# A change to a kernel

A Trainium2 kernel in Tile. Each change is traced through the code before it is run; then its result is given, and at the end why.

## The inputs

From the reference program:

~~~python
D_MODEL = 2048
BATCH = 1
SEQ = 256
DEPTH = 2
GRID_W = 64
HEAD_DIM = 128
MIX_WIDTH = D_MODEL
EPS = 1e-6
A_WIDTH = MIX_WIDTH // 2
A_GROUPS = 8
A_GROUP_DIM = A_WIDTH // A_GROUPS
CHUNK = 128
B_WIDTH = MIX_WIDTH - A_WIDTH
HYENA_ORDER = 2
HYENA_EMB = 33
HYENA_BANDS = (HYENA_EMB - 1) // 2
HYENA_FFN = 64
HYENA_TARGET = 1e-2
HYENA_FAST = 0.3
HYENA_SLOW = 1.5
AB_IN = 2 * A_WIDTH + (HYENA_ORDER + 1) * B_WIDTH
C_WIDTH = MIX_WIDTH // 2
C_HEADS = C_WIDTH // HEAD_DIM
NA_KH = 8
NA_KW = 16
D_WIDTH = MIX_WIDTH - C_WIDTH
D_HEADS = 8
D_HALF = D_WIDTH // (2 * D_HEADS)
Q_BLOCK = 128
ROPE_THETA = 10000.0
CD_IN = 3 * C_WIDTH + 3 * D_WIDTH
D_FF = 256 * ((8 * D_MODEL // 3 + 255) // 256)
N_EVEN = (DEPTH + 1) // 2
N_ODD = DEPTH // 2
kernel_name = 'hybrid_gmlp_hyena_natten_diffattn_encoder'
_first_inputs = setup_inputs
~~~

The reference program's inputs, by name, type and shape:

~~~text
x: float32 [1, 256, 2048]
norm_mix: float32 [2, 2048]
norm_ffn: float32 [2, 2048]
w_out: float32 [2, 2048, 2048]
ffn_up: float32 [2, 2048, 11264]
ffn_conv_w: float32 [2, 3, 11264]
ffn_conv_b: float32 [2, 11264]
ffn_down: float32 [2, 5632, 2048]
final_norm: float32 [2048]
ab_w_in: float32 [1, 2048, 5120]
a_vnorm: float32 [1, 1024]
a_ws: float32 [1, 8, 128, 128]
a_bs: float32 [1, 8, 128]
b_conv_w: float32 [1, 3, 3072]
b_conv_b: float32 [1, 3072]
b_filt_w1: float32 [1, 33, 64]
b_filt_b1: float32 [1, 64]
b_filt_w2: float32 [1, 64, 64]
b_filt_b2: float32 [1, 64]
b_filt_w3: float32 [1, 64, 4096]
b_filt_freq: float32 [1, 2, 64]
b_skip: float32 [1, 2, 1024]
cd_w_in: float32 [1, 2048, 6144]
c_rpb: float32 [1, 8, 15, 31]
d_lambda: float32 [1, 4, 64]
d_subln: float32 [1, 128]
~~~

## The kernel

This version passes the check below.

~~~python
import math
from collections import deque
from contextlib import ExitStack
import numpy as np
import concourse.bass as bass
import concourse.tile as tile
from concourse import mybir
from concourse.masks import make_identity
from concourse._compat import with_exitstack
F32 = mybir.dt.float32
BF16 = mybir.dt.bfloat16
F32R = mybir.dt.float32r
AF = mybir.ActivationFunctionType
ALU = mybir.AluOpType
AX = mybir.AxisListType
PSUM = bass.MemoryType.PSUM
P = 128
T = 256
NT = 2
D = 2048
NB = 512
KT = D // P
FF = 5632
EPS = 1e-6
AW = 1024
HALF = 512
MAGIC = 12582912.0
TWO_PI = 2.0 * math.pi
C1 = 6.28125
C2 = float(np.float32(TWO_PI - C1) - np.float32(0))
C2 = float((np.float32(C2).view(np.int32) & np.int32(-4096)).view(np.float32))
C3 = TWO_PI - C1 - C2
PI_LIM = 3.1415925
LAM_INIT = 0.8 - 0.6 * math.exp(-0.3 * 1)
FFN_HALVES = [(0, 6), (6, 11)]
OUT_PARTS = [(0, 12), (12, 4)]
N_RAW = 4
N_SPLIT = 4
CK = 2
LEAD_DMA = 6
LEAD_SPLIT = 2
LC_WAIT = 4
WARM = 16
X_AFTER = 5
TAIL = 3
def bc(ap, pos, n):
    u = ap.unsqueeze(pos)
    shape = list(u.shape)
    shape[pos] = n
    return u.to_broadcast(shape)
@with_exitstack
def trunk(ctx: ExitStack, tc: tile.TileContext, A, out, dbg=None):
    nc = tc.nc
    ACT, DVE, PE, POOL = nc.scalar, nc.vector, nc.tensor, nc.gpsimd
    cp = ctx.enter_context(tc.tile_pool(name="cp", bufs=1))
    wp = ctx.enter_context(tc.tile_pool(name="wp", bufs=1))
    ep = ctx.enter_context(tc.tile_pool(name="ep", bufs=1))
    ps = ctx.enter_context(tc.tile_pool(name="ps", bufs=1, space=PSUM))
    uid = [0]
    def nm(s):
        uid[0] += 1
        return f"{s}{uid[0]}"
    def acc_tile():
        return ps.tile([P, NB], F32, tag="acc", name=nm("acc"), bufs=4)
    def tp_tile():
        return ps.tile([P, NB], F32, tag="tp", name=nm("tp"), bufs=4)
    def dump(key, ap):
        if dbg is not None and key in dbg:
            nc.gpsimd.dma_start(dbg[key], ap)
    chunks = []
    def plan(w, k0, nk, c0):
        for k in range(k0, k0 + nk, CK):
            chunks.append((w, k, c0))
    def plan_block(w, c0):
        plan(w, 0, KT, c0)
    w_in = [A["ab_w_in"], A["cd_w_in"]]
    IN0 = [AW, AW + NB, 0, NB]
    for h in range(2):
        IN0 += [2048 + s * 1024 + h * HALF for s in range(3)]
    IN1 = []
    for base in (0, 3072):
        for g in range(2):
            IN1 += [base + s * 1024 + g * NB for s in (2, 0, 1)]
    for layer, cols in enumerate((IN0, IN1)):
        for c0 in cols:
            plan_block(w_in[layer], c0)
        for k0, nk in OUT_PARTS:
            for n in range(4):
                plan(A["w_out"][layer], k0, nk, n * NB)
        for b0, b1 in FFN_HALVES:
            for b in range(b0, b1):
                plan_block(A["ffn_up"][layer], b * NB)
                plan_block(A["ffn_up"][layer], FF + b * NB)
            for n in range(4):
                plan(A["ffn_down"][layer], 4 * b0, 4 * (b1 - b0), n * NB)
    raws, splits = {}, {}
    st = {"dma": 0, "split": 0, "use": 0}
    def issue_dma(i):
        w, k, c0 = chunks[i]
        r = wp.tile([P, CK, NB], F32, tag="raw", name=nm("raw"), bufs=N_RAW)
        for c in range(CK if i == 0 else 1):
            cs = slice(c, c + 1 if i == 0 else CK)
            nc.sync.dma_start(r[:, cs], w[k // CK, c0 // NB][:, cs])
        raws[i] = r
        if X_AFTER <= i < X_AFTER + 4:
            load_x(i - X_AFTER)
    def issue_split(i):
        r = raws.pop(i)
        pool, kind, bufs = (wp, "", N_SPLIT) if i < len(chunks) - TAIL else (st["fin"], "x", TAIL)
        wh = pool.tile([P, CK, NB], F32R, tag="wh" + kind, name=nm("wh"), bufs=bufs)
        wl = pool.tile([P, CK, NB], F32R, tag="wl" + kind, name=nm("wl"), bufs=bufs)
        for c in range(CK if i == 0 else 1):
            cs = slice(c, c + 1 if i == 0 else CK)
            cpy = ACT.copy(wh[:, cs], r[:, cs])
            if i < 2:
                tc.keep_in_program_order(cpy)
            DVE.tensor_tensor(wl[:, cs], r[:, cs], wh[:, cs].bitcast(F32), ALU.subtract)
        splits[i] = (wh, wl)
    def feed(i):
        with tc.high_priority():
            while st["dma"] < min(len(chunks), i + LEAD_DMA):
                issue_dma(st["dma"])
                st["dma"] += 1
            while st["split"] < min(len(chunks), i + LEAD_SPLIT):
                issue_split(st["split"])
                st["split"] += 1
    soon, later = deque(), deque()
    BLOCKED = object()
    def step(q):
        for task in list(q):
            try:
                if next(task) is not BLOCKED:
                    return True
            except StopIteration:
                q.remove(task)
                return True
        return False
    def between():
        for _ in range(len(soon)):
            step(soon)
        if later:
            step(later)
    def settle():
        while soon or later:
            between()
    def gemm(xs, w, k0, c0, first_done=None):
        accs = [acc_tile() for _ in range(NT)]
        n = len(xs)
        held = []
        def products(j, wh, wl, t):
            ts_ = slice(t * P, (t + 1) * P)
            for q in range(CK):
                xh, xl = xs[j + q]()
                first, last = j + q == 0, j + q == n - 1
                PE.matmul(accs[t], lhsT=xh[:, ts_], rhs=wh[:, q], start=first, stop=False)
                PE.matmul(accs[t], lhsT=xh[:, ts_], rhs=wl[:, q], start=False, stop=False)
                mm = PE.matmul(accs[t], lhsT=xl[:, ts_], rhs=wh[:, q], start=False, stop=last)
            return mm
        for j in range(0, n, CK):
            i = st["use"]
            st["use"] += 1
            feed(i)
            assert chunks[i][1:] == (k0 + j, c0), (chunks[i], k0, j, c0)
            wh, wl = splits.pop(i)
            mm = products(j, wh, wl, 0)
            if i >= len(chunks) - TAIL:
                held.append((j, wh, wl))
                continue
            mm = products(j, wh, wl, 1)
            with tc.issue_after(mm.ins):
                if j + CK < n:
                    between()
                elif later:
                    step(later)
        if held:
            first_done(accs[0])
            for h in held:
                products(*h, 1)
        return accs
    class Parts:
        def __init__(self, h, l):
            self.h, self.l, self.done = h, l, set()
        def tile(self, k):
            def get():
                assert k in self.done, k
                return self.h[:, k], self.l[:, k]
            return get
        def tiles(self, n):
            return [self.tile(k) for k in range(n)]
        def wrote(self, k, n=1):
            self.done.update(range(k, k + n))
    def mm3(o, ah, al, bh, bl, start, stop):
        PE.matmul(o, lhsT=ah, rhs=bh, start=start, stop=False)
        PE.matmul(o, lhsT=ah, rhs=bl, start=False, stop=False)
        PE.matmul(o, lhsT=al, rhs=bh, start=False, stop=stop)
    def split_to(hi, lo, src):
        ACT.copy(hi, src)
        DVE.tensor_tensor(lo, src, hi.bitcast(F32), ALU.subtract)
    x_sb = cp.tile([P, NT, D], F32, tag="x", name="x_sb")
    def load_x(n):
        nc.sync.dma_start(
            x_sb[:, :, n * NB:(n + 1) * NB],
            A["x"][:, n * NB:(n + 1) * NB].rearrange("(t p) c -> p t c", p=P))
    gains = cp.tile([P, 4, KT], F32, tag="gains", name="gains")
    ident = cp.tile([P, P], F32, tag="ident", name="ident")
    make_identity(nc, ident)
    nhalf = cp.tile([P, 16], F32, tag="nhalf", name="nhalf")
    POOL.memset(nhalf, -0.5)
    ones = cp.tile([P, 1], F32, tag="ones", name="ones")
    POOL.memset(ones, 1.0)
    hth = cp.tile([P, KT, T], F32R, tag="hth", name="hth")
    htl = cp.tile([P, KT, T], F32R, tag="htl", name="htl")
    def rsqrt_to(dst, ssq, n, width):
        m = ep.tile([P, width], F32, tag="rsq", name=nm("rsq"), bufs=2)
        DVE.tensor_scalar(m, ssq, 1.0 / n, EPS, op0=ALU.mult, op1=ALU.add)
        return POOL.tensor_tensor(dst, m, nhalf[:, :width], ALU.pow)
    def e_tile():
        return ep.tile([P, NB], F32, tag="e", name=nm("e"), bufs=3)
    def junk_tile():
        return ep.tile([P, NB], BF16, tag="junk", name=nm("junk"), bufs=1)
    def split_x(n, xt, ks):
        for k in ks:
            kt = 4 * n + k
            g = gains[:, 0, kt:kt + 1]
            hi = ACT.activation(hth[:, kt], xt[:, k], AF.Copy, scale=g)
            if n == 0:
                tc.keep_in_program_order(hi)
            DVE.scalar_tensor_tensor(htl[:, kt], xt[:, k], g, hth[:, kt].bitcast(F32),
                                     op0=ALU.mult, op1=ALU.subtract)
            n0.h.wrote(kt)
        return hi
    class Norm:
        def __init__(self, gi):
            self.gi = gi
            self.ss = ep.tile([P, NT, 4], F32, tag="ss", name=nm("ss"), bufs=2)
            self.h = Parts(hth, htl)
        def squares(self, n, ts=range(NT)):
            for t in ts:
                ACT.activation(junk_tile(), x_sb[:, t, n * NB:(n + 1) * NB], AF.Square,
                               accum_out=self.ss[:, t, n:n + 1])
        def turn(self, n):
            for j in range(2):
                tp = tp_tile().rearrange("p (k t) -> p k t", k=2)
                tp = [tp[:, 0], tp[:, 1]]
                for q in range(2):
                    kt = 4 * n + 2 * j + q
                    for t in range(NT):
                        PE.transpose(tp[q][:, t * P:(t + 1) * P],
                                     x_sb[:, t, kt * P:(kt + 1) * P], ident)
                for q in range(2):
                    kt = 4 * n + 2 * j + q
                    g = gains[:, self.gi, kt:kt + 1]
                    ACT.activation(hth[:, kt], tp[q], AF.Copy, scale=g)
                    DVE.scalar_tensor_tensor(htl[:, kt], tp[q], g, hth[:, kt].bitcast(F32),
                                             op0=ALU.mult, op1=ALU.subtract)
                    self.h.wrote(kt)
        def turn_soon(self, n):
            def run():
                self.turn(n)
                yield
            soon.append(run())
        def finish(self):
            s = ep.tile([P, NT], F32, tag="ssum", name=nm("ssum"), bufs=2)
            DVE.tensor_reduce(s, self.ss, AX.X, ALU.add)
            self.rs = ep.tile([P, NT], F32, tag="rs", name=nm("rs"), bufs=2)
            return rsqrt_to(self.rs, s, D, NT)
    def add_residual(accs, n, ts=range(NT)):
        for t in ts:
            xs = x_sb[:, t, n * NB:(n + 1) * NB]
            DVE.tensor_tensor(xs, accs[t], xs, ALU.add)
    def evac(accs, rs):
        es = []
        for t in range(NT):
            e = e_tile()
            ACT.activation(e, accs[t], AF.Copy, scale=rs[:, t:t + 1])
            es.append(e)
        return es
    def transposed(es):
        tps = []
        for j in range(2):
            tp = tp_tile().rearrange("p (k t) -> p k t", k=2)
            for q in range(2):
                f = 2 * j + q
                for t in range(NT):
                    PE.transpose(tp[:, q, t * P:(t + 1) * P], es[t][:, f * P:(f + 1) * P], ident)
            tps.append(tp)
        return tps
    def dwconv(es, cw, base, dst):
        tps = transposed(es)
        for f in range(4):
            tp = tps[f // 2][:, f % 2]
            w = cw[:, base + f]
            d = dst[:, f]
            ACT.activation(d, tp, AF.Identity, bias=w[:, 3:4], scale=w[:, 1:2])
            DVE.scalar_tensor_tensor(d[:, 1:T], tp[:, 0:T - 1], w[:, 0:1], d[:, 1:T],
                                     op0=ALU.mult, op1=ALU.add)
            DVE.scalar_tensor_tensor(d[:, 0:T - 1], tp[:, 1:T], w[:, 2:3], d[:, 0:T - 1],
                                     op0=ALU.mult, op1=ALU.add)
    def mixed(mix, k):
        def get():
            while mix[k // 4] is None or k % 4 not in mix[k // 4].done:
                between()
            return mix[k // 4].tile(k % 4)()
        return get
    def out_proj(layer, mix, norm):
        for part, (k0, nk) in enumerate(OUT_PARTS):
            xs = [mixed(mix, k) for k in range(k0, k0 + nk)]
            for n in range(4):
                accs = gemm(xs, A["w_out"][layer], k0, n * NB)
                add_residual(accs, n)
                if part == 1:
                    norm.squares(n)
                    norm.turn_soon(n)
    def ffn(layer, pre, norm, each, ending=None):
        with tc.tile_pool(name=f"ffn{layer}", bufs=1) as fp:
            g = Parts(fp.tile([P, 24, T], F32R, tag="gth", name=nm("gth")),
                      fp.tile([P, 24, T], F32R, tag="gtl", name=nm("gtl")))
            cw = fp.tile([P, 2 * FF // P, 4], F32, tag="cw", name=nm("cw"))
            nc.gpsimd.dma_start(cw, A["ffn_conv"][layer])
            pair = []
            def glu(es, s, c0, k):
                d = fp.tile([P, 4, T], F32, tag=f"cv{s}", name=nm("cv"), bufs=2)
                dwconv(es, cw, c0 // P, d)
                pair.append(d)
                if s == 0:
                    ACT.activation(d, d, AF.Silu)
                else:
                    gt, vt = pair
                    pair.clear()
                    DVE.tensor_tensor(gt, gt, vt, ALU.mult)
                    split_to(g.h[:, k:k + 4], g.l[:, k:k + 4], gt)
                    g.wrote(k, 4)
                yield
            for part, (b0, b1) in enumerate(FFN_HALVES):
                g.done.clear()
                for b in range(b0, b1):
                    for s in range(2):
                        c0 = s * FF + b * NB
                        accs = gemm(pre.h.tiles(KT), A["ffn_up"][layer], 0, c0)
                        if part == 0 and b == 0 and s == 0:
                            pre.finish()
                        soon.append(glu(evac(accs, pre.rs), s, c0, 4 * (b - b0)))
                for n in range(4):
                    end = ending if part == 1 and n == 3 else None
                    accs = gemm(g.tiles(4 * (b1 - b0)), A["ffn_down"][layer], 4 * b0, n * NB,
                                end and (lambda acc: end([acc], 0)))
                    if end:
                        end(accs, 1)
                        continue
                    add_residual(accs, n)
                    if part == 1:
                        norm.squares(n)
                        each(n)
            settle()
    def layer0(pre, norm):
        with ExitStack() as es_:
            mp = es_.enter_context(tc.tile_pool(name="mix0", bufs=1))
            def mt(shape, tag, dt=F32, bufs=1):
                return mp.tile(shape, dt, tag=tag, name=nm(tag), bufs=bufs)
            def mix_tile(i):
                return Parts(mt([P, 4, T], f"mh{i}", F32R), mt([P, 4, T], f"ml{i}", F32R))
            xt = [mt([P, 4, T], f"m{hl}{i}") for i in range(2) for hl in "hl"]
            with tc.high_priority():
                ACT.dma_start(gains, A["gains"])
                for k in range(2):
                    ACT.dma_start(xt[0][:, 2 * k:2 * k + 2], A["xt"][0, :, 2 * k:2 * k + 2])
                for n in range(1, 4):
                    ACT.dma_start(xt[n], A["xt"][n])
                for _ in range(3):
                    issue_dma(st["dma"])
                    st["dma"] += 1
            begin(xt)
            mix = [None] * 3
            w_in = A["ab_w_in"]
            fsm = mt([P, 4], "fsm")
            w1 = mt([33, 64], "w1")
            w2 = mt([64, P], "w2")
            zt = mt([33, T], "ko")
            fh = mt([P, 4, P], "fh", F32R)
            fl = mt([P, 4, P], "fl", F32R)
            gh = mt([P, 4, T], "gh", F32R)
            gl = mt([P, 4, T], "gl", F32R)
            hcw = mt([P, 24, 4], "hcw")
            skip = mt([P, 2, 8], "skip")
            avg = mt([P, AW], "w")
            wst = mt([P, 8, P], "tm")
            bst = mt([P, 8], "bst")
            def load_constants():
                for tl, key in ((fsm, "filt_small"), (w1, "b_filt_w1"), (w2, "filt_w2"), (zt, "filt_z"),
                                (fh, "dft_f_hi"), (fl, "dft_f_lo"), (wst, "a_wst"), (bst, "a_bst")):
                    nc.gpsimd.dma_start(tl, A[key])
                nc.gpsimd.dma_start(avg, A["a_vnorm"].partition_broadcast(P))
                for tl, key in ((hcw, "hy_conv"), (skip, "hy_skip"), (gh, "dft_g_hi"), (gl, "dft_g_lo")):
                    nc.gpsimd.dma_start(tl, A[key])
            CQ = 256
            hs = mt([P, T], "hs")
            hd = mt([P, T], "hd")
            def filt_mlp():
                for _ in range(5):
                    yield
                h = zt
                for i, w in enumerate((w1, w2)):
                    r = P if i else 64
                    pt = tp_tile()[:r, :T]
                    PE.matmul(pt, lhsT=w, rhs=h, start=True, stop=True)
                    a = mt([r, T], "uv")
                    DVE.tensor_scalar(a, pt, fsm[:r, i:i + 1], fsm[:r, 2 + i:3 + i],
                                      op0=ALU.add, op1=ALU.mult)
                    m = mt([r, T], "zh")
                    DVE.tensor_scalar(m, a, 1.0 / TWO_PI, MAGIC, op0=ALU.mult, op1=ALU.add)
                    DVE.tensor_scalar(m, m, MAGIC, None, op0=ALU.subtract)
                    for c in (C1, C2, C3):
                        DVE.scalar_tensor_tensor(a, m, -c, a, op0=ALU.mult, op1=ALU.add)
                    DVE.tensor_scalar(a, a, PI_LIM, -PI_LIM, op0=ALU.min, op1=ALU.max)
                    h = hs if i else mt([64, T], "zl")
                    ACT.activation(h, a, AF.Sin)
                    yield
                    yield
                DVE.memset(hs[64:, 0:1], 0.0)
                DVE.tensor_scalar(hd[:64], hs[:64], -1.0, None, op0=ALU.mult)
                DVE.tensor_copy(hd[64:], hs[64:])
            def forward(ah, al, per):
                pe, po = (tp_tile().rearrange("p (j c) -> p j c", j=2) for _ in range(2))
                for p, o in ((1, po), (0, pe)):
                    for r in range(2):
                        i = (p, r) if per else (p,)
                        mm3(o[:, r], fh[:, 2 * p + r], fl[:, 2 * p + r],
                            ah[(slice(None),) + i], al[(slice(None),) + i], True, True)
                return pe, po
            def butterfly(pe, po, dst):
                t = mt([P, 2, CQ], "ko")
                ACT.copy(t, po)
                DVE.tensor_tensor(dst[:, 0], pe, t, ALU.add)
                DVE.tensor_tensor(dst[:, 1], pe, t, ALU.subtract)
            def filt_unit(half, order, kq, rn):
                for pc in range(2):
                    c0 = half * HALF + pc * CQ
                    win = mt([P, 2, CQ], "uh")
                    w3 = mt([P, CQ], "ul")
                    with tc.issue_after(gate_op.ins):
                        nc.gpsimd.dma_start(win, A["decay"][:, :, c0:c0 + CQ])
                        nc.gpsimd.dma_start(w3, A["filt_w3"][:, order, c0:c0 + CQ])
                    sd = mt([P, 2, 2, CQ], "uv")
                    sdh = mt([P, 2, 2, CQ], "zh", F32R)
                    sdl = mt([P, 2, 2, CQ], "zl", F32R)
                    ha = mt([P, CQ], "ha")
                    for p in range(2):
                        pt = tp_tile().rearrange("p (j c) -> p j c", j=2)
                        for j, h in enumerate((hs, hd)):
                            PE.matmul(pt[:, j], lhsT=h[:, p * P:(p + 1) * P], rhs=w3,
                                      start=True, stop=True)
                        DVE.tensor_tensor(sd[:, p], pt, bc(win[:, p], 1, 2), ALU.mult)
                        split_to(sdh[:, p], sdl[:, p], sd[:, p])
                        ab = mt([P, 2, CQ], "ko")
                        ACT.activation(ab, sd[:, p], AF.Abs)
                        DVE.tensor_tensor(ab[:, 0] if p else ha, ab[:, 0], ab[:, 1], ALU.max)
                    DVE.tensor_tensor(ha, ha, ab[:, 0], ALU.add)
                    yield
                    yield
                    pe, po = forward(sdh, sdl, True)
                    butterfly(pe, po, kq[pc])
                    pn = tp_tile()
                    for q in range(2):
                        PE.matmul(pn[:, q:q + 1], lhsT=ha[:, q * P:(q + 1) * P], rhs=ones,
                                  start=True, stop=True)
                    nrm = mt([P, 2], "nrm")
                    DVE.tensor_scalar(nrm, pn[:, :2], 256.0, None, op0=ALU.mult)
                    DVE.reciprocal(rn[:, 2 * pc:2 * pc + 2], nrm)
                    yield
            def long_conv(half, order, u, kq, rn, dst):
                def back(pc, wh, wl):
                    py = tp_tile().rearrange("p (q s) -> p q s", q=2)
                    for q in range(2):
                        cs = slice(q * P, (q + 1) * P)
                        for i, r in ((0, 0), (1, 0), (0, 1), (1, 1)):
                            mm3(py[:, q], wh[:, i, r, cs], wl[:, i, r, cs],
                                gh[:, 2 * i + r], gl[:, 2 * i + r], i + r == 0, i + r == 2)
                        f = 2 * pc + q
                        ACT.activation(dst[:, f], u[:, f], AF.Copy,
                                       scale=skip[:, order, 4 * half + f:4 * half + f + 1])
                        dv = dst[:, f].rearrange("p (s two) -> p two s", two=2)
                        DVE.scalar_tensor_tensor(dv, py[:, q].rearrange("p (two s) -> p two s", two=2), rn[:, f:f + 1], dv,
                                                 op0=ALU.mult, op1=ALU.add)
                for pc in range(2):
                    uh = mt([P, 2, CQ], "uh", F32R)
                    ul = mt([P, 2, CQ], "ul", F32R)
                    tu = tp_tile().rearrange("p (j c) -> p j c", j=2)
                    for q in range(2):
                        uv_ = u[:, 2 * pc + q].rearrange("p (s two) -> p two s", two=2)
                        for p in range(2):
                            PE.transpose(tu[:, p, q * P:(q + 1) * P], uv_[:, p], ident)
                    split_to(uh, ul, tu)
                    yield
                    pe, po = forward(uh, ul, False)
                    uv = mt([P, 2, 2, CQ], "uv")
                    butterfly(pe, po, uv)
                    k = kq[pc]
                    w = mt([P, 2, 2, CQ], "w")
                    tm = mt([P, 2, 2, CQ], "tm")
                    DVE.tensor_tensor(tm, k, uv, ALU.mult)
                    DVE.tensor_tensor(w[:, :, 0], tm[:, :, 0], tm[:, :, 1], ALU.add)
                    DVE.tensor_tensor(tm[:, :, 0], k[:, :, 0], uv[:, :, 1], ALU.mult)
                    DVE.tensor_tensor(tm[:, :, 1], k[:, :, 1], uv[:, :, 0], ALU.mult)
                    DVE.tensor_tensor(w[:, :, 1], tm[:, :, 0], tm[:, :, 1], ALU.subtract)
                    wh = mt([P, 2, 2, CQ], "zh", F32R)
                    wl = mt([P, 2, 2, CQ], "zl", F32R)
                    split_to(wh, wl, w)
                    for _ in range(LC_WAIT):
                        yield
                    back(pc, wh, wl)
                    yield
            def spatial(n, gu, gv):
                for j in range(2):
                    sp = tp_tile().rearrange("p (g t c) -> p g t c", g=2, t=2)
                    for q in range(2):
                        g = 2 * j + q
                        PE.matmul(sp[:, q], lhsT=wst[:, 4 * n + g],
                                  rhs=gv[:, :, g * P:(g + 1) * P], start=True, stop=True)
                        us = gu[:, :, g * P:(g + 1) * P]
                        DVE.scalar_tensor_tensor(us, sp[:, q], bst[:, 4 * n + g:4 * n + g + 1], us,
                                                 op0=ALU.add, op1=ALU.mult)
                yield
                yield
                for j, tp in enumerate(transposed([gu[:, t] for t in range(NT)])):
                    if mix[n] is None:
                        mix[n] = mix_tile(n)
                    split_to(mix[n].h[:, 2 * j:2 * j + 2], mix[n].l[:, 2 * j:2 * j + 2], tp)
                mix[n].wrote(0, 4)
                yield
            kqs, rns = {}, {}
            def filt(half, order, tags):
                kq = [mt([P, 2, 2, CQ], tg) for tg in tags]
                rn = mt([P, 4], f"rn{half}{order}")
                kqs[half, order], rns[half, order] = kq, rn
                yield from filt_unit(half, order, kq, rn)
            gate = mt([P, 1], "gate")
            gate_op = POOL.tensor_copy(gate, xt[3][:, 3, T - 1:])
            with tc.issue_after(gate_op.ins):
                load_constants()
            later.append(filt_mlp())
            later.append(filt(0, 0, ("ka0", "ka1")))
            later.append(filt(0, 1, ("kb0", "kb1")))
            later.append(filt(1, 0, ("mh3", "ml3")))
            gvs = []
            ssv = mt([P, NT, 2], "ssv")
            for n in range(2):
                accs = gemm(pre.h.tiles(KT), w_in, 0, AW + n * NB)
                if n == 0:
                    pre.finish()
                gv = mt([P, NT, NB], ("cx0", "cx1")[n])
                for t in range(NT):
                    ACT.activation(gv[:, t], accs[t], AF.Gelu, scale=pre.rs[:, t:t + 1])
                    ACT.activation(junk_tile(), gv[:, t], AF.Square, accum_out=ssv[:, t, n:n + 1])
                gvs.append(gv)
            sv = mt([P, NT], "sv")
            DVE.tensor_reduce(sv, ssv, AX.X, ALU.add)
            rsv = mt([P, NT], "rsv")
            rsqrt_to(rsv, sv, AW, NT)
            for n in range(2):
                for t in range(NT):
                    DVE.scalar_tensor_tensor(gvs[n][:, t], gvs[n][:, t], rsv[:, t:t + 1],
                                             avg[:, n * NB:(n + 1) * NB],
                                             op0=ALU.mult, op1=ALU.mult)
            for n in range(2):
                accs = gemm(pre.h.tiles(KT), w_in, 0, n * NB)
                gu = mt([P, NT, NB], "cx2")
                for t in range(NT):
                    ACT.activation(gu[:, t], accs[t], AF.Gelu, scale=pre.rs[:, t:t + 1])
                later.appendleft(spatial(n, gu, gvs[n]))
            mix.append(None)
            def conv_task(es, s, half, cx):
                d = mt([P, 4, T], f"cx{s}")
                dwconv(es, hcw, s * 8 + half * 4, d)
                cx[("u", 0) if s == 0 else s] = d
                yield
            def filt_late(half, order, tags):
                while (0, 0) not in convolved:
                    yield BLOCKED
                yield from filt(half, order, tags)
            def order_task(half, order, cx):
                while ("u", order) not in cx:
                    yield BLOCKED
                u = cx["u", order]
                yield from long_conv(half, order, u, kqs[half, order], rns[half, order], u)
                convolved.add((half, order))
                while order + 1 not in cx:
                    yield BLOCKED
                d = cx[order + 1]
                DVE.tensor_tensor(d, d, u, ALU.mult)
                if order == 0:
                    cx["u", 1] = d
                else:
                    m = mix[2 + half] = mix_tile(2 + half)
                    split_to(m.h, m.l, d)
                    m.wrote(0, 4)
                yield
            cxs = [{}, {}]
            convolved = set()
            later.append(order_task(0, 0, cxs[0]))
            later.append(filt_late(1, 1, ("ka0", "ka1")))
            later.append(order_task(0, 1, cxs[0]))
            later.append(order_task(1, 0, cxs[1]))
            later.append(order_task(1, 1, cxs[1]))
            for half in range(2):
                for s in range(3):
                    accs = gemm(pre.h.tiles(KT), w_in, 0, 2048 + s * 1024 + half * HALF)
                    soon.append(conv_task(evac(accs, pre.rs), s, half, cxs[half]))
            out_proj(0, mix, norm)
    def layer1(pre, norm):
        with ExitStack() as es_:
            mp = es_.enter_context(tc.tile_pool(name="mix1", bufs=1))
            def mt(shape, tag, dt=F32, bufs=1):
                return mp.tile(shape, dt, tag=tag, name=nm(tag), bufs=bufs)
            mix = [Parts(mt([P, 4, T], f"mh{i}", F32R), mt([P, 4, T], f"ml{i}", F32R))
                   for i in range(4)]
            w_in = A["cd_w_in"]
            rope = mt([P, NT, 2, 64], "rope")
            nc.gpsimd.dma_start(rope, A["rope"])
            sub = mt([P, 1], "sub")
            nc.gpsimd.dma_start(sub, A["d_subln"].rearrange("(p o) -> p o", o=1))
            subs = mt([P, 1], "subs")
            DVE.tensor_scalar(subs, sub, 1.0 - LAM_INIT, None, op0=ALU.mult)
            lp = mt([P, 2, 2, 64], "lp")
            nc.gpsimd.dma_start(lp, A["d_lambda"].partition_broadcast(P))
            lpr = mt([P, 2, 64], "lpr")
            DVE.tensor_tensor(lpr, lp[:, :, 0], lp[:, :, 1], ALU.mult)
            le = mt([P, 2], "le")
            DVE.tensor_reduce(le, lpr, AX.X, ALU.add)
            ACT.activation(le, le, AF.Exp)
            lam = mt([P, 1], "lam")
            DVE.tensor_tensor(lam, le[:, 0:1], le[:, 1:2], ALU.subtract)
            DVE.tensor_scalar(lam, lam, LAM_INIT, None, op0=ALU.add)
            def pv_split(src):
                tp = tp_tile().rearrange("p (k t) -> p k t", k=2)
                for kt in range(2):
                    for t in range(NT):
                        PE.transpose(tp[:, kt, t * P:(t + 1) * P],
                                     src[:, t, kt * P:(kt + 1) * P], ident)
                ph = mt([P, 2, T], "ph", F32R)
                pl = mt([P, 2, T], "pl", F32R)
                split_to(ph, pl, tp)
                return ph, pl
            def split_v(accs):
                vh = mt([P, NT, NB], "vh", F32R, 2)
                vl = mt([P, NT, NB], "vl", F32R, 2)
                for t in range(NT):
                    ACT.activation(vh[:, t], accs[t], AF.Copy, scale=pre.rs[:, t:t + 1])
                    DVE.scalar_tensor_tensor(vl[:, t], accs[t], pre.rs[:, t:t + 1],
                                             vh[:, t].bitcast(F32), op0=ALU.mult, op1=ALU.subtract)
                return vh, vl
            def turn_qk(es, name, dst, rotary):
                th = mt([P, 4, T], name + "h", F32R)
                tl = mt([P, 4, T], name + "l", F32R)
                if rotary:
                    rot = []
                    for t, e in enumerate(es):
                        ev = e.rearrange("p (m two d) -> p m two d", two=2, d=32)
                        a = mt([P, 8, 2, 32], "ra", F32, 2)
                        b = mt([P, 8, 2, 32], "rb")
                        cos = rope[:, t, 0].rearrange("p (two d) -> p two d", two=2)
                        sin = rope[:, t, 1].rearrange("p (two d) -> p two d", two=2)
                        DVE.tensor_tensor(a, ev, bc(cos, 1, 8), ALU.mult)
                        for i in range(2):
                            DVE.tensor_tensor(b[:, :, i], ev[:, :, 1 - i], bc(sin[:, i], 1, 8), ALU.mult)
                        DVE.tensor_tensor(a, a, b, ALU.add)
                        rot.append(a.rearrange("p m two d -> p (m two d)"))
                    es = rot
                dst[name] = None
                if rotary:
                    yield
                    yield
                    yield
                for j, tp in enumerate(transposed(es)):
                    split_to(th[:, 2 * j:2 * j + 2], tl[:, 2 * j:2 * j + 2], tp)
                dst[name] = th, tl
                yield
            def load_bias(head):
                bias = mt([P, NT, 4, 64], "bias", F32, 2)
                for r in range(4):
                    nc.gpsimd.dma_start(bias[(r % 2) * 64:(r % 2) * 64 + 64, r // 2],
                                        A["rpb_band"][head, :, 3 - r:7 - r])
                return bias.rearrange("p t r c -> p t (r c)")
            sc_c = float(np.float32(128.0 ** -0.5))
            sc_d = float(np.float32(64.0 ** -0.5))
            def heads(first, second, third):
                a, b = {}, {}
                for h in range(5):
                    if h < 4:
                        a[h] = first(h)
                    yield
                    if h:
                        third(h - 1, b.pop(h - 1))
                    yield
                    if h < 4:
                        yield
                        b[h] = second(a.pop(h))
                        yield
            def na_heads(g, dst):
                while dst.get("k") is None:
                    yield BLOCKED
                (qh, ql), (kh, kl), (vh, vl) = dst["q"], dst["k"], dst["v"]
                def weights(hh):
                    bias = load_bias(4 * g + hh)
                    sc = tp_tile().rearrange("p (t k) -> p t k", t=2)
                    for t in range(NT):
                        ts_ = slice(t * P, (t + 1) * P)
                        mm3(sc[:, t], qh[:, hh, ts_], ql[:, hh, ts_], kh[:, hh], kl[:, hh], True, True)
                    s_sb = mt([P, NT, T], "s0", F32, 2)
                    DVE.scalar_tensor_tensor(s_sb, sc, sc_c, bias, op0=ALU.mult, op1=ALU.add)
                    nmx = mt([P, NT], "nmx", F32, 2)
                    DVE.tensor_reduce(nmx, s_sb, AX.X, ALU.max, negate=True)
                    sm = mt([P, NT], "sm", F32, 2)
                    for t in range(NT):
                        ACT.activation(s_sb[:, t], s_sb[:, t], AF.Exp, bias=nmx[:, t:t + 1],
                                       accum_out=sm[:, t:t + 1])
                    rc = mt([P, NT], "rc", F32, 2)
                    DVE.reciprocal(rc, sm)
                    for t in range(NT):
                        DVE.tensor_scalar(s_sb[:, t], s_sb[:, t], rc[:, t:t + 1], None, op0=ALU.mult)
                    return s_sb
                def values(hh, pp):
                    ph, pl = pp
                    ov = tp_tile()[:, :T]
                    for kt in range(2):
                        hs_ = slice(hh * P, (hh + 1) * P)
                        mm3(ov, vh[:, kt, hs_], vl[:, kt, hs_], ph[:, kt], pl[:, kt], kt == 0, kt == 1)
                    split_to(mix[g].h[:, hh], mix[g].l[:, hh], ov)
                    mix[g].wrote(hh)
                yield from heads(weights, pv_split, values)
            def da_heads(g, dst):
                while dst.get("k") is None:
                    yield BLOCKED
                (qh, ql), (kh, kl), (vh, vl) = dst["q"], dst["k"], dst["v"]
                ob = mt([P, NT, 4, P], "ob")
                def weights(hh):
                    es, rcs = [], []
                    for m in range(2):
                        rws = slice(64 * m, 64 * m + 64)
                        sc = tp_tile().rearrange("p (t k) -> p t k", t=2)
                        for t in range(NT):
                            ts_ = slice(t * P, (t + 1) * P)
                            mm3(sc[:, t], qh[rws, hh, ts_], ql[rws, hh, ts_],
                                kh[rws, hh], kl[rws, hh], True, True)
                        nmx = mt([P, NT], "nmx", F32, 2)
                        DVE.tensor_reduce(nmx, sc, AX.X, ALU.max, negate=True)
                        nms = mt([P, NT], "nms", F32, 2)
                        DVE.tensor_scalar(nms, nmx, sc_d, None, op0=ALU.mult)
                        sm = mt([P, NT], "sm", F32, 2)
                        e = mt([P, NT, T], f"s{m}", F32, 2)
                        for t in range(NT):
                            ACT.activation(e[:, t], sc[:, t], AF.Exp, bias=nms[:, t:t + 1], scale=sc_d,
                                           accum_out=sm[:, t:t + 1])
                        rc = mt([P, NT], f"rc{m}", F32, 2)
                        DVE.reciprocal(rc, sm)
                        es.append(e)
                        rcs.append(rc)
                    DVE.tensor_scalar(rcs[1], rcs[1], lam, None, op0=ALU.mult)
                    for t in range(NT):
                        DVE.tensor_scalar(es[1][:, t], es[1][:, t], rcs[1][:, t:t + 1], None, op0=ALU.mult)
                        DVE.scalar_tensor_tensor(es[0][:, t], es[0][:, t], rcs[0][:, t:t + 1], es[1][:, t],
                                                 op0=ALU.mult, op1=ALU.subtract)
                    return es[0]
                def values(hh, pp):
                    ph, pl = pp
                    ov = tp_tile().rearrange("p (t q d) -> p t q d", t=2, q=2)[:, :, 0]
                    for t in range(NT):
                        ts_ = slice(t * P, (t + 1) * P)
                        for kt in range(2):
                            hs_ = slice(hh * P, (hh + 1) * P)
                            mm3(ov[:, t], ph[:, kt, ts_], pl[:, kt, ts_], vh[:, kt, hs_], vl[:, kt, hs_],
                                kt == 0, kt == 1)
                    ACT.copy(ob[:, :, hh], ov)
                yield from heads(weights, pv_split, values)
                so = mt([P, NT, 4], "so")
                for t in range(NT):
                    for hh in range(4):
                        ACT.activation(junk_tile()[:, :P], ob[:, t, hh], AF.Square,
                                       accum_out=so[:, t, hh:hh + 1])
                ro = mt([P, NT, 4], "ro")
                rsqrt_to(ro.rearrange("p t h -> p (t h)"), so.rearrange("p t h -> p (t h)"), P, 8)
                for t in range(NT):
                    for hh in range(4):
                        DVE.tensor_scalar(ob[:, t, hh], ob[:, t, hh], ro[:, t, hh:hh + 1], None, op0=ALU.mult)
                yield
                yield
                yield
                m = mix[2 + g]
                for j, tp in enumerate(transposed([ob[:, t].rearrange("p h d -> p (h d)") for t in range(NT)])):
                    k = 2 * j
                    ACT.activation(m.h[:, k:k + 2], tp, AF.Copy, scale=subs)
                    DVE.scalar_tensor_tensor(m.l[:, k:k + 2], tp, subs, m.h[:, k:k + 2].bitcast(F32),
                                             op0=ALU.mult, op1=ALU.subtract)
                m.wrote(0, 4)
                yield
            for base, mixer in ((0, na_heads), (3072, da_heads)):
                for g in range(2):
                    dst = {}
                    for s, name in ((2, "v"), (0, "q"), (1, "k")):
                        accs = gemm(pre.h.tiles(KT), w_in, 0, base + s * 1024 + g * NB)
                        if base == 0 and g == 0 and name == "v":
                            pre.finish()
                        if name == "v":
                            dst["v"] = split_v(accs)
                        else:
                            soon.append(turn_qk(evac(accs, pre.rs), name, dst, base > 0))
                    later.append(mixer(g, dst))
            out_proj(1, mix, norm)
    n0, n1, n2, n3, n4 = Norm(0), Norm(1), Norm(2), Norm(3), Norm(None)
    def begin(xt):
        ACT.copy(nhalf[:, 8:], nhalf[:, :8])
        warm = tp_tile()
        for _ in range(WARM):
            PE.transpose(warm[:, :P], ident, ident)
        split_x(0, xt[0], [0])
        issue_split(st["split"])
        st["split"] += 1
        split_x(0, xt[0], [1])
        issue_split(st["split"])
        st["split"] += 1
        split_x(0, xt[0], [2, 3])
        def run():
            for n in range(1, 4):
                last = split_x(n, xt[n], range(4))
                yield
            with tc.issue_after(last.ins):
                for n in range(4):
                    n0.squares(n)
        soon.append(run())
    layer0(n0, n1)
    dump("x1", x_sb)
    ffn(0, n1, n2, n2.turn_soon)
    dump("x2", x_sb)
    layer1(n2, n3)
    dump("x3", x_sb)
    fin = ctx.enter_context(tc.tile_pool(name="fin", bufs=1))
    st["fin"] = fin
    fg = fin.tile([P, D], F32, tag="fg", name="fg")
    nc.gpsimd.dma_start(fg, A["final_norm"].partition_broadcast(P))
    def gained(n):
        for t in range(NT):
            xs = x_sb[:, t, n * NB:(n + 1) * NB]
            DVE.tensor_tensor(xs, xs, fg[:, n * NB:(n + 1) * NB], ALU.mult)
    def ending(accs, t):
        add_residual(accs, 3, [t])
        n4.squares(3, [t])
        s = fin.tile([P, 1], F32, tag="s", name=nm("s"), bufs=2)
        DVE.tensor_reduce(s, n4.ss[:, t], AX.X, ALU.add)
        rs = fin.tile([P, 1], F32, tag="frs", name=nm("frs"), bufs=2)
        rsqrt_to(rs, s, D, 1)
        for n in (3, 0, 1, 2):
            xs = x_sb[:, t, n * NB:(n + 1) * NB]
            if n == 3:
                DVE.scalar_tensor_tensor(xs, xs, rs, fg[:, n * NB:(n + 1) * NB],
                                         op0=ALU.mult, op1=ALU.mult)
            elif n == 0:
                ACT.activation(xs, xs, AF.Copy, scale=rs)
            else:
                DVE.tensor_scalar(xs, xs, rs, None, op0=ALU.mult)
            q = nc.scalar if n == 0 else nc.sync
            q.dma_start(out[t * P:(t + 1) * P, n * NB:(n + 1) * NB], xs)
    ffn(1, n3, n4, gained, ending)
def _round12(a):
    b = a.astype(np.float32).view(np.uint32).astype(np.uint64)
    b = b + 0x7FF + ((b >> 12) & 1)
    return (b & 0xFFFFF000).astype(np.uint32).view(np.float32)
def _constants():
    f4 = np.float32
    c = {}
    f = np.arange(128) + 0.5
    s = np.arange(128)
    ff = np.empty((P, 4, P))
    gg = np.empty((P, 4, 2, P))
    for p in range(2):
        ang = np.pi * np.outer(2 * s + p, f) / 256.0
        for r, fn in enumerate((np.cos, np.sin)):
            ff[:, 2 * p + r] = fn(ang)
            gg[:, r, p] = fn(ang).T
            gg[:, 2 + r, p] = (1 - 2 * p) * fn(ang).T
    for key, m in (("dft_f", ff), ("dft_g", gg.reshape(P, 4, T))):
        hi = _round12(m.astype(f4))
        c[key + "_hi"] = hi
        c[key + "_lo"] = _round12((m - hi).astype(f4))
    order = np.concatenate([np.arange(0, T, 2), np.arange(1, T, 2)])
    t = (np.arange(T, dtype=f4) / f4(T - 1)).astype(f4)
    w = (f4(2.0 * math.pi) * np.arange(T, dtype=f4) / f4(T)).astype(f4)
    st = np.arange(15, dtype=f4) / f4(15)
    bands = np.append(f4(1e-4) * (f4(1) - st) + f4(15) * st, f4(15)).astype(f4)
    wb = (w[:, None] * bands[None]).astype(f4)
    z = np.concatenate([t[:, None], np.cos(wb), -np.sin(wb)], axis=1).astype(f4)
    c["filt_z"] = np.ascontiguousarray(z[order].T)
    mx, mn = math.log(1e-2) / 0.3, math.log(1e-2) / 1.5
    st = np.arange(1023, dtype=f4) / f4(1023)
    deltas = np.abs(np.append(f4(mn) * (f4(1) - st) + f4(mx) * st, f4(mx)).astype(f4))
    dec = np.exp(-t[:, None] * deltas).astype(f4)
    c["decay"] = np.ascontiguousarray(dec[order].reshape(2, P, 1024).transpose(1, 0, 2))
    inv = (f4(1) / (f4(10000.0) ** (np.arange(32, dtype=f4) * f4(2.0) / f4(64)))).astype(f4)
    ang = (np.arange(T, dtype=f4)[:, None] * inv[None]).astype(f4)
    co, si = np.cos(ang).astype(f4), np.sin(ang).astype(f4)
    rope = np.stack([np.concatenate([co, co], 1), np.concatenate([-si, si], 1)], 1)
    c["rope"] = np.ascontiguousarray(rope.reshape(2, P, 2, 64).transpose(1, 0, 2, 3))
    return c
def _arrays(inp):
    i = {k: np.asarray(v) for k, v in inp.items()}
    a = _constants()
    def col(v):
        return v.reshape(-1, P).T
    a["x"] = i["x"][0]
    a["xt"] = i["x"][0].T.reshape(4, 4, P, T).transpose(0, 2, 1, 3)
    a["gains"] = np.stack([col(i["norm_mix"][0]), col(i["norm_ffn"][0]),
                           col(i["norm_mix"][1]), col(i["norm_ffn"][1])], 1)
    def tiles(w):
        lead, (k, n) = w.shape[:-2], w.shape[-2:]
        w = w.reshape(*lead, k // (CK * P), CK, P, n // NB, NB)
        j = len(lead)
        return w.transpose(*range(j), j, j + 3, j + 2, j + 1, j + 4)
    for key in ("w_out", "ffn_up", "ffn_down"):
        a[key] = tiles(i[key])
    for key in ("ab_w_in", "cd_w_in"):
        a[key] = tiles(i[key][0])
    a["final_norm"] = i["final_norm"]
    def conv(w, b):
        return np.concatenate([w, b[None]], 0).reshape(4, -1, P).transpose(2, 1, 0)
    a["ffn_conv"] = np.stack([conv(i["ffn_conv_w"][l], i["ffn_conv_b"][l]) for l in range(2)])
    a["hy_conv"] = conv(i["b_conv_w"][0], i["b_conv_b"][0])
    a["hy_skip"] = i["b_skip"][0].reshape(2, 8, P).transpose(2, 0, 1)
    small = np.stack([i["b_filt_b1"][0], i["b_filt_b2"][0],
                      i["b_filt_freq"][0, 0], i["b_filt_freq"][0, 1]], 1)
    a["filt_small"] = np.concatenate([small, small], 0)
    a["b_filt_w1"] = i["b_filt_w1"][0]
    w2 = i["b_filt_w2"][0]
    a["filt_w2"] = np.concatenate([w2, w2], 1)
    a["filt_w3"] = i["b_filt_w3"][0].reshape(64, 2, 2, 1024).transpose(2, 0, 1, 3).reshape(P, 2, 1024)
    a["a_vnorm"] = i["a_vnorm"][0]
    a["a_wst"] = i["a_ws"][0].transpose(2, 0, 1)
    a["a_bst"] = i["a_bs"][0].T
    a["rpb_band"] = np.full((8, 64, 7, 64), -1e30, np.float32)
    for c in range(64):
        c0 = min(max(c - 8, 0), 64 - 16)
        a["rpb_band"][:, c, :, c0:c0 + 16] = i["c_rpb"][0][:, 4:11, c0 - c + 15:c0 - c + 31]
    a["d_lambda"] = i["d_lambda"][0].reshape(2, 2, 64)
    a["d_subln"] = i["d_subln"][0]
    return {k: np.ascontiguousarray(v) for k, v in a.items()}
def kernel(**inputs):
    import concourse.bacc as bacc
    from concourse.bass_utils import run_bass_kernel_spmd
    nc = bacc.Bacc("TRN2", target_bir_lowering=False, num_devices=1)
    host = _arrays(inputs)
    arrays, aps = {}, {}
    for k, v in host.items():
        arrays[f"in_{k}"] = v
        aps[k] = nc.dram_tensor(f"in_{k}", v.shape, mybir.dt.from_np(v.dtype), kind="ExternalInput").ap()
    o = nc.dram_tensor("out_0", (T, D), F32, kind="ExternalOutput").ap()
    with tile.TileContext(nc) as tc:
        trunk(tc, aps, o)
    r = run_bass_kernel_spmd(nc, [arrays], core_ids=[0])
    return r.results[0]["out_0"].reshape(1, T, D)
~~~

## The check

Each version is built for the chip and then run in the instruction-level simulator with its race detector on. The run must end, and the outputs must be finite and agree with the reference within bounds. A version can fail by a data race, a semaphore race, a deadlock, NaN or inf, wrong values, a read of memory that it has not written, or a refusal by the build. The simulator fills memory that was never written with NaN and refuses most reads of bytes that still belong to an earlier tile. Tile gives a tile its slot at its first write; tiles of one tag take their slots in the order in which the code first writes them, while other ready work may be reordered; a deadlock over slots is found when the kernel is built. The race detector takes semaphore waits and drains, with what follows from them, as order. Queue order serves between TensorE's matmuls and transposes, except in the row-tile case below; on another engine it does not order a compute instruction's write after an earlier compute instruction's read, whatever the distance. It also counts as data races, when nothing orders them, two engines on one PSUM bank and 32-partition quadrant, reads included; two matmuls from different row tiles of one tiling mode into one bank and quadrant; and two Pool instructions in which different Q7 cores both read or both write the same 16 partitions, the cores being counted from each operand's start partition. A wait on an engine's compute instruction covers its earlier compute instructions. Most reads of SBUF or PSUM bytes last written under another tensor's name are refused, padding included.

## Change 1, to the kernel above

~~~diff
--- before.py
+++ after.py
@@ -41,7 +41,8 @@
 LEAD_SPLIT = 2
 LC_WAIT = 4
 WARM = 16
-X_AFTER = 5
+XT_AFTER = {2: 1, 4: 2, 6: 3}
+X_AFTER = {7: 0, 9: 1, 11: 2, 12: 3}
 TAIL = 3
 def bc(ap, pos, n):
     u = ap.unsqueeze(pos)
@@ -102,8 +103,10 @@
             cs = slice(c, c + 1 if i == 0 else CK)
             nc.sync.dma_start(r[:, cs], w[k // CK, c0 // NB][:, cs])
         raws[i] = r
-        if X_AFTER <= i < X_AFTER + 4:
-            load_x(i - X_AFTER)
+        if i in XT_AFTER:
+            nc.sync.dma_start(st["xt"][XT_AFTER[i]], A["xt"][XT_AFTER[i]])
+        if i in X_AFTER:
+            load_x(X_AFTER[i])
     def issue_split(i):
         r = raws.pop(i)
         pool, kind, bufs = (wp, "", N_SPLIT) if i < len(chunks) - TAIL else (st["fin"], "x", TAIL)
@@ -364,9 +367,8 @@
                 ACT.dma_start(gains, A["gains"])
                 for k in range(2):
                     ACT.dma_start(xt[0][:, 2 * k:2 * k + 2], A["xt"][0, :, 2 * k:2 * k + 2])
-                for n in range(1, 4):
-                    ACT.dma_start(xt[n], A["xt"][n])
-                for _ in range(3):
+                st["xt"] = xt
+                for _ in range(5):
                     issue_dma(st["dma"])
                     st["dma"] += 1
             begin(xt)
@@ -543,15 +545,18 @@
             later.append(filt(1, 0, ("mh3", "ml3")))
             gvs = []
             ssv = mt([P, NT, 2], "ssv")
-            for n in range(2):
-                accs = gemm(pre.h.tiles(KT), w_in, 0, AW + n * NB)
-                if n == 0:
-                    pre.finish()
+            def gelu_v(accs, n):
                 gv = mt([P, NT, NB], ("cx0", "cx1")[n])
                 for t in range(NT):
                     ACT.activation(gv[:, t], accs[t], AF.Gelu, scale=pre.rs[:, t:t + 1])
                     ACT.activation(junk_tile(), gv[:, t], AF.Square, accum_out=ssv[:, t, n:n + 1])
                 gvs.append(gv)
+                yield
+            for n in range(2):
+                accs = gemm(pre.h.tiles(KT), w_in, 0, AW + n * NB)
+                soon.append(gelu_v(accs, n))
+            while soon:
+                between()
             sv = mt([P, NT], "sv")
             DVE.tensor_reduce(sv, ssv, AX.X, ALU.add)
             rsv = mt([P, NT], "rsv")
@@ -820,11 +825,14 @@
         split_x(0, xt[0], [2, 3])
         def run():
             for n in range(1, 4):
-                last = split_x(n, xt[n], range(4))
-                yield
-            with tc.issue_after(last.ins):
-                for n in range(4):
-                    n0.squares(n)
+                split_x(n, xt[n], range(4))
+                yield
+            for n, wait in enumerate((3, 1, 3, 1)):
+                for _ in range(wait):
+                    yield
+                n0.squares(n)
+            n0.finish()
+            yield
         soon.append(run())
     layer0(n0, n1)
     dump("x1", x_sb)
~~~

### Trace

1. The diff in order.
   - Constants: `X_AFTER` becomes the map `{7: 0, 9: 1, 11: 2, 12: 3}`, and a new map `XT_AFTER = {2: 1, 4: 2, 6: 3}` appears.
   - `issue_dma`: loads of `st["xt"][1..3]` go on the sync queue behind weight chunks 2, 4 and 6; the `x_sb` loads go behind 7, 9, 11 and 12.
   - `layer0`: the three `ACT.dma_start(xt[n], ...)` loads go, `st["xt"] = xt` comes in, and five chunks (not three) are issued before `begin(xt)`. Tags: raw, mh0, ml0, mh1, ml1.
   - `gelu_v`: the Gelu and Square work becomes a task on `soon`, and `pre.finish()` leaves the loop. Tags cx0, cx1, acc, ssv.
   - `begin`'s `run`: squares are spaced by yields, and `n0.finish()` is called there.

2. Five chunks against `N_RAW = 4`. Raw tiles 0 to 3 fill four slots. Chunk 4 needs the slot of chunk 0, whose readers are the two copies and subtracts of `issue_split(0)`, traced later in `begin`. Can this lock? Those readers need raw 0, wh and wl slots (four each, all free) and nothing from chunk 4 or anything behind it on the sync queue. `split_x(0, xt[0], [0])` reads xt[0] and gains, both loaded from ACT's queue. So split 0 runs, raw 0 is released, and chunk 4 follows; xt[2], traced behind it, is at most delayed. Chunks 5 and 6 wait on splits 1 and 2 in the same manner. Split 2 is issued in `feed(1)` and needs raw 2 alone. No cycle.

3. When is each xt load issued? Before `begin`, i runs 0, 1, 2, 3, 4. At i=2 xt[1] is loaded; at i=4 xt[2]. xt[3] belongs to i=6. `feed(0)` issues up to `0 + LEAD_DMA` = 6, so chunk 5 only. `feed(1)` issues chunk 6 and with it xt[3]. Thus xt[3]'s first write is traced inside the first `gemm`, at its second chunk.

4. Who reads xt[3]? `run` splits xt[1], xt[2] and xt[3] at the first, second and third `between()`. The third follows chunk 2, after `feed(1)`, so those reads come after the write in trace order. That reader is satisfied.

5. Another reader stands in unchanged code: `gate_op = POOL.tensor_copy(gate, xt[3][:, 3, T - 1:])`. It lies in `layer0` after `begin(xt)` and the tile declarations, before `later.append(filt_mlp())` and before the first `gemm`. Does any write of xt[3] precede it? Previously `ACT.dma_start(xt[n], A["xt"][n])` for n=3 did, in the high-priority block above. That line is removed. Chunk 6 has not been issued at this point: `st["dma"]` is 5, and `feed` is called only from `gemm`.

6. Could dependency tracking turn the gate to wait for the later DMA? Dependencies come from the access history in trace order: at the gate, xt[3] has no earlier write, so no read-after-write edge exists. The later DMA would instead be ordered after the gate's read. High priority around `feed` does not reverse such a dependency. Hence the gate reads one element per partition of `m` tile "ml1" (xt[3]) before anything has been written under that name. The tag has no earlier tile either: xt[3] is the first user of ml1. The location is fresh mix0 space, read on every schedule, whether the tile has a slot by then or not. That `gate` is never consumed does not help: the read itself is of unwritten bytes.

7. The deferred statistics. `run` resumes: 1 to 3 split; 4, 5 and 6 yield the wait of three; 7 does `squares(0)` and yields. The first gemm has seven `between()` calls, one step each, so resume 7 is its last. `load_x(0)` is at chunk 7, issued in `feed(2)`, before it. In the second gemm `soon` holds `run` and gelu 0, so two steps of the front task per call: resume 8 does `squares(1)`, 8 to 10 yield three, 11 does `squares(2)`, 12 does `squares(3)` and `finish`, 13 ends `run`, 14 starts gelu 0 in the fourth call. `load_x(3)` is at chunk 12, issued in `feed(7)`, and x slices 1 and 2 come at 9 and 11, issued in `feed(4)` and `feed(6)`. All four precede their reads. `pre.rs` exists before gelu 0 reads it.

8. PSUM accumulators: gemm 0 takes two acc slots and gemm 1 the other two. Gelu 0 is traced within gemm 1, gelu 1 in `while soon: between()`, before gemm 2 first writes a third pair. The slots cycle without a lock. `gvs` receives 0 and then 1, and both ssv columns are written before `DVE.tensor_reduce(sv, ssv, ...)`. Apart from gelu 1, the extra `between()` calls only advance `later` tasks.

9. Operands: sync-queue DMAs of F32 `[P, 4, T]` from DRAM to SBUF are plain copies, which the Trainium skill's DMA page assigns to HWDGE. No new compute operand form arises; tags and shapes are unchanged.

10. Weighing: steps 2, 4, 7, 8 and 9 close. Step 5 does not: the gate's read of xt[3] precedes its first write in trace order, with no edge that could hold it back. It is certain on every schedule and comes early, before the first gemm. The build might object to a tile read before it has a slot, but the printed lines show a read of never-written memory, so that is the forecast.

Verdict before the run: it reads memory that it has not written, or goes out of bounds (chance of passing: 4 in 100).

### Result

The version read memory that it had not written, or went out of bounds.

~~~text
RuntimeError: Attempt to read data for sbuf tensor ml19_91 (id: 21) accessed memory that's uninitialized
~~~

## Trying a fix

Step 5 found this fault: the message's ml19 is tag ml1 with count 9, xt[3], which gate_op reads before chunk 6 brings its load. The gate has to read a tile already loaded in trace order; xt[2], loaded behind chunk 4, is the latest such tile.

~~~diff
--- before.py
+++ after.py
@@ -537,5 +537,5 @@
                 yield from filt_unit(half, order, kq, rn)
             gate = mt([P, 1], "gate")
-            gate_op = POOL.tensor_copy(gate, xt[3][:, 3, T - 1:])
+            gate_op = POOL.tensor_copy(gate, xt[2][:, 3, T - 1:])
             with tc.issue_after(gate_op.ins):
                 load_constants()
~~~

The load of xt[2] is traced before begin(xt), so the gate gains a wait for that DMA. It is traced behind chunk 4, which needs only split 0 to release raw 0; split 0 needs nothing that follows the gate, so no cycle appears. Slots, tags and spaces stay the same. The build had already passed. The remaining risk is a fault in the deferred squares, finish or gelu_v that the early read hid, which the trace's steps 7 and 8 make unlikely. Chance of passing: 90 in 100.

The patched version passed the check.

The pass confirms that the gate's read now has a producer in trace order; the patched version was not run on a chip. This cures the fault. It gives up holding the constant loads behind `xt[3]`: they may now overlap that load. An untested alternative is to move the loads of `xt[2]` and `xt[3]` to chunks 3 and 4, leaving the gate as it was.

## Why change 1 failed

The rule that decides the case comes from the check: most reads of memory that was never written are refused, and the gate's `tensor_copy` is one of them. Tile orders accesses by their trace order, so the later load can only be ordered after the gate's read. Before the change, the ACT loop in `layer0` wrote `xt[3]` ahead of the gate.

On a chip (not run) the output would not suffer: nothing in the code reads `gate`, which serves only to hold back later loads.

The trace in hindsight. Step 5 decided it, with step 3's order of the loads. Step 6 rightly ruled out a rescuing edge from the later load.

Step 10 left open whether the build would object first; the result shows that the simulator refused the read. The patched version's pass supports the closings in steps 2, 7 and 8 in the simulator.

To carry over. When loads are moved later in the traced program, search for every reader of the moved tile, including dummy reads used only as a scheduling gate, and check that the load is traced before each one.
